# A change to a kernel

A Trainium2 kernel in raw Bass. Each change is traced through the code before it is run; then its result is given, and at the end why.

## The inputs

From the reference program:

~~~python
D_MODEL = 1024
BATCH = 1
SEQ = 256
DEPTH = 1
N_META = 16
POOL_WIDTH = D_MODEL // 2
POOL_WINDOWS = (2, 4, 8, 16)
POOL_GROUP = POOL_WIDTH // len(POOL_WINDOWS)
N_HEADS = 8
HEAD_DIM = 64
ATTN_WIDTH = N_HEADS * HEAD_DIM
Q_BLOCK = 128
RMS_EPS = 1e-6
IN_SIZES = (POOL_WIDTH, POOL_WIDTH, ATTN_WIDTH, ATTN_WIDTH, ATTN_WIDTH, ATTN_WIDTH, N_HEADS, D_MODEL, D_MODEL)
N_IN = 2 * POOL_WIDTH + 4 * ATTN_WIDTH + N_HEADS + 2 * D_MODEL
DEPTH_2 = 2
CHUNK = 64
EPS = 1e-6
N_A_LAYERS = DEPTH_2 // 2
N_B_LAYERS = DEPTH_2 - N_A_LAYERS
A_HEADS = 6
A_HEAD_DIM = 128
A_WIDTH = A_HEADS * A_HEAD_DIM
CONV_K = 4
B_HEADS = 6
QK_NOPE = 128
QK_ROPE = 64
V_HEAD = 128
Q_LORA = 256
KV_LORA = 256
B_WIDTH = B_HEADS * V_HEAD
ROPE_THETA = 10000.0
N_MEM = 256
MEM_HEADS = 4
MEM_HEAD_DIM = 64
MEM_WIDTH = MEM_HEADS * MEM_HEAD_DIM
D_FF = 2816
MIX_WIDTH = A_WIDTH + MEM_WIDTH
A_IN = 4 * A_WIDTH + 2 * A_HEADS + MEM_WIDTH
B_IN = Q_LORA + MEM_WIDTH
_drawn_inputs = setup_inputs
def setup_inputs(seed=0):
    out = dict(first_inputs(seed))
    for name, value in second_inputs(seed + 1).items():
        if name != "x":
            out[name + "_2"] = value
    return out
def setup_inputs(seed=0):
    import zlib
    import numpy as np
    out = dict(_drawn_inputs(seed))
    spreads = {}
    factors = {'norm_g': 4.756,
     'ffn1_norm_2': 4.481,
     'mix_norm_2': 3.507,
     'ffn2_norm_2': 5.605,
     'mem_norm_2': 8.0,
     'a_out_norm_2': 5.469,
     'b_q_norm_2': 8.0,
     'kv_in_norm_2': 8.0,
     'kv_lat_norm_2': 8.0,
     'final_norm_2': 2.814}
    for name, (base, spread) in spreads.items():
        noise = np.random.default_rng([zlib.crc32(name.encode()), seed]).standard_normal(out[name].shape)
        drawn = base * np.exp(spread * noise) if base else spread * noise
        out[name] = __import__('jax').numpy.asarray(drawn.astype(out[name].dtype))
    for name, factor in factors.items():
        out[name] = (out[name] * factor).astype(out[name].dtype)
    return out
~~~

## The kernel

This version passes the check below. Parts that the changes do not touch are left out, as marked.

~~~python
from contextlib import ExitStack
import numpy as np
import concourse.bass as bass
from concourse import mybir
F32 = mybir.dt.float32
F32R = mybir.dt.float32r
I32 = mybir.dt.int32
ALU = mybir.AluOpType
ACT = mybir.ActivationFunctionType
AX = mybir.AxisListType
P = 128
D = 1024
KC = D // P
SEQ = 256
META = 16
TOK = META + SEQ
# ... lines 17 to 19 left out
DH, DK = 6, 128
# ... lines 21 to 44 left out
RING = 4
UNIT = 11 * P
# ... lines 47 to 64 left out
def in_tile(t):
    return FIRST_TILE["in_a"] + (t if t < 3 else t + 1)
# ... lines 67 to 76 left out
C_CONV = C_POOL + 4
C_OUTG = C_CONV + 72
# ... lines 79 to 83 left out
C_INV = C_ALOG + 1
N_PARAM = C_INV + 1
LEVELS, GROUPS = 7, 2
K_ID = 0
K_ONE = K_ID + P
# ... lines 89 to 100 left out
FORGET, MEM_A, MEM_B, MLA, HEADS = 0, 8, 12, 16, 22
# ... lines 102 to 110 left out
def outputs_before(a):
    return (min(a, MLA) - MEM_A) // 2 + max(a - MLA, 0)
def program(nc, dram, out):
    with ExitStack() as ctx:
        def place(name, at, shape, dtype=F32):
            return (nc.alloc_sbuf_tensor_at(name, list(shape), dtype, offset=at),
                    (at + int(np.prod(shape[1:])) * 4 + 31) // 32 * 32)
        x, at = place("x", (nc.sbuf_base + 31) // 32 * 32, [P, KC, SEQ])
        xg, at = place("xg", at, [P, 2, KC, TOK], F32R)
        xg_hi, xg_lo = xg[:, 0], xg[:, 1]
        at_raw = at
        raw, at = place("raw", at, [P, RAW, 2, UNIT])
        w_hi, at = place("w_hi", at, [P, RING, UNIT], F32R)
        w_lo, at = place("w_lo", at, [P, RING, UNIT], F32R)
        acc, at = place("acc", at, [P, TOK])
        sq, at = place("sq", at, [P, 2, TOK])
        root, at = place("root", at, [P, TOK])
        rstd, at = place("rstd", at, [P, TOK])
        rstd_mem, at = place("rstd_mem", at, [P, SEQ])
        par, at = place("par", at, [P, N_PARAM])
        const, at = place("const", at, [P, N_CONST])
        mem_k, at = place("mem_k", at, [P, 2, 2, SEQ])
        mem_v, at = place("mem_v", at, [P, 2, 2, SEQ])
        scaled, _ = place("scaled", at - 4 * 4 * 2 * SEQ, [P, KC, SEQ])
# ... lines 135 to 141 stand in the diff
        mix_end = at
        spread_r, _ = place("spread_r", at, [P, 2, P])
        gate_n, at = place("gate_n", at, [P, 2, SEQ])
        gate_s, at = place("gate_s", at, [P, 2, SEQ])
        hid, at_kv = place("hid", at, [P, 2, SEQ])
        xk_hi, at = place("xk_hi", at_kv, [P, KC, SEQ], F32R)
        xk_lo, at = place("xk_lo", at, [P, KC, SEQ], F32R)
        assert at <= nc.sbuf_usable_end
        c_kv, at = place("c_kv", free0 + 10 * 4 * SEQ, [P, 2, SEQ])
        c_hi, at = place("c_hi", at, [P, 2, SEQ], F32R)
        c_lo, at = place("c_lo", at, [P, 2, SEQ], F32R)
        rot_k, at = place("rot_k", at, [P, 2, SEQ])
        k_nope, at = place("k_nope", at_kv, [P, 6, SEQ])
        k_rope, at = place("k_rope", at, [P, 2, SEQ])
        v_mla, at = place("v_mla", at, [P, 2, 6 * P])
        assert at <= nc.sbuf_usable_end
        qz, at_k1 = place("qz", free0, [P, 8, SEQ])
        k1, at = place("k1", at_k1, [P, 4, TOK])
        v1, at = place("v1", at, [P, 2, 4, 192])
        v_meta, at = place("v_meta", at, [P, 512])
        v_turn, at = place("v_turn", at, [P, 64])
        s_meta, at = place("s_meta", at, [P, 2, P])
        pt1, at = place("pt1", at, [P, 640])
        z_attn, at_z = place("z_attn", at, [P, 4, SEQ])
        turns4, _ = place("turns4", at, [P, 4, SEQ])
        z_pool, at_u = place("z_pool", at_z, [P, 4, SEQ])
        u1, at = place("u1", at_u, [P, 4, TOK])
# ... lines 169 to 171 left out
        y1, at = place("y1", at_y, [P, 4, SEQ])
        assert at <= nc.sbuf_usable_end
        x0, at = place("x0", at_g, [P, KC, TOK])
        wf = par[:, 0:184]
        wf_hi, at = place("wf_hi", at, [P, 184], F32R)
        wf_lo, at = place("wf_lo", at, [P, 184], F32R)
        assert at <= at_m
        s1, at = place("s1", at_g, [P, 8, N_MASK1])
        pool_tmp, at = place("pool_tmp", at, [P, 2, TOK])
        assert at <= at_m
        sq_in, _ = place("sq_in", at_m, [P, KC, TOK])
        cb, at = place("cb", at_m, [P, 8, TOK])
        bias, at = place("bias", at, [P, 2, N_MASK1])
        assert at <= nc.sbuf_usable_end
        lf, at = place("lf", at_z, [8, SEQ + META])
        lf2, at = place("lf2", at, [8, SEQ + META])
        c8, at = place("c8", at, [8, TOK])
        assert at <= at_u
        pos, at = place("pos", at_u, [P, SEQ], I32)
        ang, at = place("ang", at, [P, SEQ])
        turn, at = place("turn", at, [P, SEQ])
        assert at <= at_u + 4 * 4 * TOK
        pool_hi, at = place("pool_hi", free0, [P, 4, SEQ], F32R)
        pool_lo, at = place("pool_lo", at, [P, 4, SEQ], F32R)
        assert at <= at_k1
        y_hi, at = place("y_hi", at_u, [P, 8, SEQ], F32R)
        assert at <= at_g
        y_lo, at = place("y_lo", at_k1, [P, 8, SEQ], F32R)
        mem_hi, at = place("mem_hi", at_g, [P, KC, SEQ], F32R)
        mem_lo, at = place("mem_lo", at, [P, KC, SEQ], F32R)
        gated, at = place("gated", at_z, [P, 2, 512])
        merged, at = place("merged", at_y, [P, 2, SEQ])
        kqv, at = place("kqv", free0, [P, 18, SEQ])
        gate_a, at = place("gate_a", at, [P, DH, SEQ])
        qm_a, at_w = place("qm_a", at, [P, 2, SEQ])
        cx, at = place("cx", at_w, [P, 2, SEQ + 4])
        cy, at = place("cy", at, [P, 2, SEQ])
        csq, at_b = place("csq", at, [P, 4, SEQ])
        inv_x, at = place("inv_x", at_w, [P, GROUPS, 3, P])
# ... lines 211 to 220 stand in the diff
        om_a, _ = place("om_a", at_s, [P, 2, SEQ])
        spread, at_d = place("spread", at, [P, DH, SEQ])
        p_a, at_p = place("p_a", at, [P, 2, 512])
        pt_a, at_p = place("pt_a", at_p, [P, 512])
        assert at_p <= at_d
        dec, at = place("dec", at_d, [P, DH, SEQ])
        at_n = at + DH * SEQ * 4
        inv_f, at = place("inv_f", at_d, [P, GROUPS, 3, P])
# ... lines 229 to 235 stand in the diff
        a_t, at = place("a_t", at_a, [P, 2 * DH, P])
        assert at <= nc.sbuf_usable_end
        wba, at = place("wba", at_a, [P, 394])
        wba_hi, at = place("wba_hi", at, [P, 394], F32R)
        wba_lo, at = place("wba_lo", at, [P, 394], F32R)
        assert at <= nc.sbuf_usable_end
        tails = [at_raw + (i * UNIT + KC * P) * 4 for i in range(2 * RAW)]
        k_dec = [place(f"k_dec{i}", tails[i], [P, 3, P])[0] for i in range(2)]
        triangles = [place(f"triangles{i}", tails[2 + i], [P, n, P])[0] for i, n in enumerate((3, 3, 2))]
        cat_hi_a, at = place("cat_hi_a", free0, [P, 8, SEQ], F32R)
        cat_lo_a, at = place("cat_lo_a", at, [P, 8, SEQ], F32R)
        lat, at = place("lat", free0, [P, 2, SEQ])
        lat_hi, at = place("lat_hi", at, [P, 2, SEQ], F32R)
        lat_lo, at = place("lat_lo", at, [P, 2, SEQ], F32R)
        rot_s, at_s = place("rot_s", at, [P, 3, SEQ])
        qsq, _ = place("qsq", at, [P, 2, SEQ])
        cat_lo_b, at = place("cat_lo_b", at_s, [P, 8, SEQ], F32R)
        s_b, at = place("s_b", at, [P, 2, 512])
        pt_b, at = place("pt_b", at, [P, 512])
        qm_b, at = place("qm_b", at, [P, MEMH, SEQ])
        sq_b, _ = place("sq_b", at, [P, KC, SEQ])
        q_nope, at = place("q_nope", at, [P, 6, SEQ])
        q_rope, at = place("q_rope", at, [P, 3, SEQ])
        q_raw, _ = place("q_raw", at, [P, 3, SEQ])
        cat_hi_b, at = place("cat_hi_b", at, [P, 8, SEQ], F32R)
        assert at <= mix_end
        eps_c, one_c, half_c = small[:, 0:1], small[:, 1:2], small[:, 2:3]
# ... lines 263 to 266 left out
        ba_col = cols[:, 0:76].rearrange("p (c r) -> p c r", c=2)
        b_col, g_col = ba_col[:, :, 0:6], ba_col[:, :, 32:38]
        sums = cols[:, 80:104].rearrange("p (c h) -> p c h", c=2)
# ... lines 270 to 276 stand in the diff
            return ctx.enter_context(nc.semaphore(name))
# ... lines 278 to 280 left out
        evac = sem("evac")
        par_in, x_in, mem_in, pos_in, wba_in, const_in, mask_in = (
            sem(n) for n in ("par_in", "x_in", "mem_in", "pos_in", "wba_in", "const_in", "mask_in"))
# ... lines 284 to 289 left out
        xk_half, xk_ready = sem("xk_half"), sem("xk_ready")
# ... lines 291 to 297 stand in the diff
        scores_ready, rowmax_ready, exp_ready = sem("scores_ready"), sem("rowmax_ready"), sem("exp_ready")
        probs_ready, pt_ready, pt_copied = sem("probs_ready"), sem("pt_ready"), sem("pt_copied")
        heads_done, o_copied = sem("heads_done"), sem("o_copied")
# ... lines 301 to 315 left out
        gate_silu, tap_done = sem("gate_silu"), sem("tap_done")
# ... lines 317 to 319 left out
        rows_out, spread_in, last_ready, sums_ready, root_done, kv_ready, late_ready, vt_done, kt_done = (
# ... lines 321 to 333 stand in the diff
        scaled_ready, out_ready, stored = sem("scaled_ready"), sem("out_ready"), sem("stored")
        spread_ready, rows_ready = sem("spread_ready"), sem("rows_ready")
        ident = const[:, K_ID:K_ID + P]
        ones = const[:, K_ONE:K_ONE + P]
# ... lines 338 to 342 left out
        def piece(tensor, u, b, n=1):
            return tensor[:, u % RING, b * P:(b + n) * P]
# ... lines 345 to 355 left out
        def probs_t(a):
            return {"forget": pt1, "mem_a": pt_a}.get(kind(a), pt_b)
# ... lines 358 to 360 left out
        def joined_halves(which, t, i=0):
            return which != "b2" or t >= 2 or not isinstance(i, int)
        def chunks_of(j):
# ... lines 364 to 371 stand in the diff
            return main[3 - 3 * g]
# ... lines 373 to 376 left out
        def by_three(bank):
            return bank[:, 0:3 * P].rearrange("p (h n) -> p h n", h=3)
# ... lines 379 to 385 left out
        rec = (main[1], main[2], main[3], main[0])
# ... lines 387 to 395 left out
        def _(sp):
# ... lines 397 to 411 left out
            for j in range(2):
                half = slice(KC // 2 * j, KC // 2 * (j + 1))
# ... lines 414 to 432 left out
        def _(act):
            local = [0]
            def link(ins):
                local[0] += 1
                ins.then_inc(act_chain, 1)
                act.wait_ge(act_chain, local[0])
# ... lines 439 to 447 left out
            def slot(u, off=0):
                if u + RING < 2 * SLABS:
                    split_hi(u + RING, off)
# ... lines 451 to 490 left out
            for i in range(2):
                half = slice(i * KC * P // 2, (i + 1) * KC * P // 2)
                act.activation(w_hi[:, 0, half], raw[:, 0, 0, half], ACT.Copy).then_inc((half_hi, hi_ready)[i], 1)
            for u in range(1, RING + 2):
                if u < 3:
                    rows = slice((u - 1) * KC // 2, u * KC // 2)
                    act.activation(sq_in[:, rows, :], x0[:, rows, :], ACT.Square).then_inc(sq_ready, u)
# ... lines 498 to 500 left out
            for u in range(40):
# ... lines 502 to 509 left out
                if u == POOL_AT:
                    act.wait_ge(pool_taken, 4)
                    act.activation(y_hi[:, 0:4, :], y1[:, :, :], ACT.Copy).then_inc(y_hi_ready, 1)
                if 0 <= a - 1 < MEM_A:
                    copy_pt(a - 1)
                if u == 2:
                    act.wait_ge(f_ready, 1)
# ... lines 517 to 524 stand in the diff
                    act.wait_ge(ang_ready, 2)
# ... lines 526 to 539 left out
                if u == 22:
                    act.wait_ge(pt_ready, 9)
                    act.activation(pt1[:, 384:640], side[1][:, 0:256], ACT.Copy).then_inc(pt_copied, 1)
                    act.wait_ge(scores_ready, 8)
                    act.dma_start(mem_x[:, :, :], dram["mem"]).then_inc(mem_in, 16)
                if u == 23:
                    act.wait_ge(pooled_ready, 4)
                    act.activation(pool_hi[:, :, :], pooled[:, :, :], ACT.Copy).then_inc(pool_hi_ready, 1)
# ... lines 548 to 585 left out
            def residual(m, t, c, name, i, per):
                act.wait_ge(evac, t + m + 1 + i * per)
                row = m if isinstance(i, int) else i * per + m
# ... lines 589 to 595 left out
            def ffn(which):
# ... lines 597 to 607 left out
                def up(t, i=0):
# ... lines 609 to 623 left out
                    row = t if isinstance(i, int) else i * 4 + t
# ... lines 625 to 729 left out
            def copy_packed(g, level):
                act.wait_ge(first_ready, 2 * level - 1 + g)
                act.activation(inv_f[:, g, :, :], by_three(packed(g)), ACT.Copy).then_inc(f_copied, 1)
            for level in range(1, LEVELS):
                for g in range(GROUPS):
                    copy_packed(g, level)
                for g in range(GROUPS):
                    act.wait_ge(x_ready, 2 * level - 1 + g)
                    act.activation(inv_x[:, g, :, :], by_three(product(g)), ACT.Copy).then_inc(x_copied, 1)
            exps(MEM_A)
            for g in range(GROUPS):
                copy_packed(g, LEVELS)
# ... lines 742 to 782 stand in the diff
            root_of("kv", SEQ)
# ... lines 784 to 791 left out
            for t, tile in enumerate((FIRST_TILE["gu_b0"], FIRST_TILE["gu_b0_up"])):
# ... lines 793 to 796 left out
                act.activation(gate_s[:, t, :], gate_n[:, t, :], ACT.Silu).then_inc(silu_ready, 1)
                slot(u0 + 2 * t + 1)
                act.wait_ge(hid_ready, f * FT + t + 1)
                act.activation(h_hi[:, t, :], hid[:, t, :], ACT.Copy).then_inc(h_hi_ready, 1)
                if t == 0:
                    act.wait_ge(lat_done, 2)
                    act.activation(c_hi[:, :, :], c_kv[:, :, :], ACT.Copy).then_inc(lat_hi_ready, 1)
# ... lines 804 to 828 left out
            r0, out0 = first_unit("w_qrope"), first_unit("w_out_b")
# ... lines 830 to 883 left out
        def _(dve):
            local = [0]
            def link(ins):
                local[0] += 1
                ins.then_inc(dve_chain, 1)
                dve.wait_ge(dve_chain, local[0])
            def low(dst, src, hi):
                return dve.tensor_tensor(dst, src, hi.bitcast(F32), ALU.subtract)
# ... lines 892 to 897 left out
            def slot(u, off=0):
                if u + RING - 1 < 2 * SLABS:
                    split_lo(u + RING - 1, off)
            def unit_done(u, off=0):
                dve.wait_ge(unit_used, u + 1 + off)
# ... lines 903 to 990 left out
            def taken(dst, t, scale, rows=P, c=0):
                n = 1
                for s in dst.shape[1:]:
                    n *= s
                return dve.tensor_tensor(dst, main[t % 4][0:rows, c:c + n], scale, ALU.mult)
# ... lines 996 to 1241 left out
            def grams(h):
                bank = gram_bank(h)
                dve.wait_ge(decay_ready, h // 3 + 1)
                dve.wait_ge(gram, h + 1)
                for c in range(2):
                    dve.scalar_tensor_tensor(n_lo[:, h, c, :], bank[:, c * P:(c + 1) * P], k_rate[:, c, h:h + 1],
                                             dec[:, h, c * P:(c + 1) * P], ALU.mult, ALU.mult)
                dve.tensor_tensor(a_t[:, 2 * h:2 * h + 2, :], bank[:, SEQ:2 * SEQ].rearrange("p (c n) -> p c n", c=2),
                                  dec[:, h, :].rearrange("p (c n) -> p c n", c=2), ALU.mult).then_inc(n_ready, 1)
            def pack(g):
                dve.wait_ge(turned, g + 1)
                both = n_lo[:, heads_of(g), 0, :]
                dve.copy_predicated(both, causal.bitcast(I32).unsqueeze(1).to_broadcast([P, 3, P]),
                                    by_three(turn_bank(g))).then_inc(second_ready, 1)
                dve.wait_ge(second_ready, g + 1)
                dve.tensor_tensor(inv_c[:, g, :, :], both, level_mask(0), ALU.mult).then_inc(c_first, 1)
            def first_factor(g, level):
                dst = inv_d[:, g, :, :] if level < LEVELS else d_t[:, heads_of(g), 0, :]
                dve.wait_ge(joined, 2 * level - 1 + g)
                dve.tensor_tensor(dst, by_three(packed(g)), triangle(level), ALU.mult).then_inc(first_ready, 1)
# ... lines 1262 to 1265 left out
            def convolve(t, taps):
                for j in taps:
                    ins = dve.scalar_tensor_tensor(cy[:, t % 2, :], cx[:, t % 2, j:j + SEQ],
                                                   par[:, C_CONV + 4 * t + j:C_CONV + 4 * t + j + 1],
# ... lines 1270 to 1272 left out
                    elif j == 1:
# ... lines 1274 to 1280 stand in the diff
                    dve.wait_ge(evac, BA_TILE + 1)
                    dve.tensor_scalar(sp1[32:38, :], ba[32:38, :], par[32:38, C_DT:C_DT + 1], None, ALU.add)\
                       .then_inc(ba_dve, 1)
                unit_done(u0 + t)
                if t < 18:
                    if t >= 2:
                        dve.wait_ge(conv_done, t - 1)
                    taken(cx[:, t % 2, 3:3 + SEQ], in_tile(t), rstd[:, 0:SEQ]).then_inc(evac, 1)
                else:
                    taken(qm_a[:, t - 18, :] if t < 20 else gate_a[:, t - 20, :], in_tile(t),
                          rstd[:, 0:SEQ]).then_inc(evac, 1)
# ... lines 1292 to 1308 left out
                if t == 10:
# ... lines 1310 to 1312 left out
                    dve.reciprocal(b_col, b_col).then_inc(col_copied, 1)
# ... lines 1314 to 1325 left out
                if t == 16:
# ... lines 1327 to 1331 left out
                    dve.tensor_scalar(q_eps, sums[:, :, 6:12], EPS * DK, None, ALU.mult)
                    link(dve.tensor_tensor(k_neg, k_rate, e_g, ALU.mult))
                    dve.tensor_scalar(k_neg, k_neg, -1.0, None, ALU.mult)
# ... lines 1335 to 1351 stand in the diff
                        first_factor(g, level)
# ... lines 1353 to 1359 left out
            def by_heads(dst, bank, j, seen):
                dve.wait_ge(rec_pe, seen)
                dve.tensor_copy(dst[:, 3 * j:3 * j + 3], bank[:, 0:3 * P].rearrange("p (h n) -> p h n", h=3))\
                   .then_inc(rec_dve, 1)
# ... lines 1364 to 1367 left out
            for j in range(2):
# ... lines 1369 to 1375 stand in the diff
                for h in range(3 * j, 3 * j + 3):
# ... lines 1377 to 1415 stand in the diff
            t0, u0 = FIRST_TILE["lat"], first_unit("w_lat")
            slot(u0)
            make_rstd("kv", rstd, SEQ)
            begin_norm("kvlat")
            unit_done(u0)
            taken(c_kv[:, 0, :], t0, rstd[:, 0:SEQ]).then_inc(evac, 1)
            slot(u0 + 1)
            unit_done(u0 + 1)
            taken(c_kv[:, 1, :], t0 + 1, rstd[:, 0:SEQ]).then_inc(evac, 1)
# ... lines 1425 to 1430 left out
            taken(rot_k[:, 0, :], t0, rstd[:, 0:SEQ]).then_inc(evac, 1)
            u0, f = first_unit("w_gu_b0"), FFNS.index("b1")
            for t, tile in enumerate((FIRST_TILE["gu_b0"], FIRST_TILE["gu_b0_up"])):
                unit_done(u0 + 2 * t)
                taken(gate_n[:, t, :], tile, rstd[:, 0:SEQ]).then_inc(evac, 1)
# ... lines 1436 to 1506 left out
            r0, out0 = first_unit("w_qrope"), first_unit("w_out_b")
# ... lines 1508 to 1592 left out
        def _(gp):
            done = 0
            def link(ins):
                nonlocal done
                done += 1
                ins.then_inc(pool_chain, 1)
                gp.wait_ge(pool_chain, done)
# ... lines 1600 to 1657 left out
            gp.wait_ge(consts_set, 3)
            half = half_c.to_broadcast([P, 12]).rearrange("p (c h) -> p c h", c=2)
            gp.wait_ge(sums_ready, 1)
            gp.tensor_tensor(k_root, sums[:, :, 0:6], half, ALU.pow).then_inc(root_done, 1)
            for h in range(DH):
                gp.wait_ge(n_ready, h + 1)
                gp.tensor_tensor(a_t[:, 2 * h:2 * h + 2, :], a_t[:, 2 * h:2 * h + 2, :],
                                 causal.unsqueeze(1).to_broadcast([P, 2, P]), ALU.mult).then_inc(a_masked, 1)
            gp.wait_ge(late_ready, 1)
            gp.wait_ge(gram, DH)
# ... lines 1668 to 1670 left out
            for level in range(1, LEVELS):
                for g in range(GROUPS):
# ... lines 1673 to 1675 left out
                    else:
# ... lines 1677 to 1682 stand in the diff
            gp.wait_ge(evac, FIRST_TILE["in_b"] + 1)
# ... lines 1684 to 1687 left out
            gp.tensor_tensor(q_scale, q_var_c, half_c.to_broadcast([P, 2]), ALU.pow).then_inc(q_scaled, 1)
        @block.tensor
        def _(pe):
            def bank_of(t, off=0):
                if t >= 4:
                    pe.wait_ge(evac, t - 3 + off)
                return main[t % 4]
            def triple(dst, a_hi, a_lo, b_hi, b_lo, first, last):
                pe.matmul(dst, a_hi, b_hi, start=first, stop=False)
                pe.matmul(dst, a_lo, b_hi, start=False, stop=False)
                return pe.matmul(dst, a_hi, b_lo, start=False, stop=last)
            def unit_begin(u, off=0):
                pe.wait_ge(lo_ready, u + 1 + off)
            def unit_end(ins):
                ins.then_inc(unit_used, 1)
# ... lines 1703 to 1709 left out
            xs_hi, xs_lo = xg_hi[:, :, 0:SEQ], xg_lo[:, :, 0:SEQ]
# ... lines 1711 to 1963 left out
            def mix_out(name, hi, lo, ready):
                order = sorted(range(KC), key=lambda k: ready[k])
                for m in range(KC):
                    u, bank = first_unit("w_" + name) + m, bank_of(FIRST_TILE[name] + m)
                    unit_begin(u)
                    for n, k in enumerate(order):
                        if m == 0:
                            pe.wait_ge(cat_ready, ready[k])
# ... lines 1972 to 1986 left out
            def first_level(g):
                pe.wait_ge(evac, in_tile(22 + g) + 1)
# ... lines 1989 to 1995 stand in the diff
                if t == 2:
                    bank = bank_of(BA_TILE)
                    pe.wait_ge(small_lo, 2)
                    for k in range(KC):
                        w = slice(k * 38, k * 38 + P)
                        ins = triple(bank[:, 0:SEQ], wba_hi[:, w], wba_lo[:, w], xs_hi[:, k], xs_lo[:, k],
# ... lines 2002 to 2013 left out
                if t == 9:
                    pe.wait_ge(ba_dve, 2)
                    for c in range(2):
                        ins = pe.transpose(side[2][:, 38 * c:38 * (c + 1)], ba[:, c * P:(c + 1) * P],
                                           ident[0:38, 0:38])
                    ins.then_inc(ba_t, 1)
                if t == 13:
                    pe.wait_ge(csilu, 6)
                    for j in range(2):
                        if j == 1:
                            pe.wait_ge(col_copied, 3)
# ... lines 2025 to 2032 stand in the diff
                    elif h == 1:
# ... lines 2034 to 2043 left out
                if t in (19, 21, 23):
# ... lines 2045 to 2049 left out
                        pe.wait_ge(vt_done, j)
                    for i in range(4):
# ... lines 2052 to 2075 stand in the diff
                        pe.wait_ge(vt_done, 3)
# ... lines 2077 to 2088 left out
            def each(banks, parts, waits):
                for j in range(2):
                    for sem_, value in waits[j]:
                        pe.wait_ge(sem_, value)
                    for h in range(3 * j, 3 * j + 3):
                        dst = banks[j][:, (h - 3 * j) * P:(h - 3 * j + 1) * P]
# ... lines 2095 to 2101 stand in the diff
            for g in range(GROUPS):
# ... lines 2103 to 2105 left out
            turn_probs(MEM_A)
# ... lines 2107 to 2113 stand in the diff
                 (((rec_dve, 1),), ((rec_dve, 2),)))
# ... lines 2115 to 2117 left out
            each(rec[0:2], [(lambda h: d_t[:, h, 1, :], lambda h: rhs1[:, h, :])],
                 (((rec_dve, 7),), ((rec_dve, 10),)))
# ... lines 2120 to 2163 stand in the diff
                    ins = out_rows(m, (2 * j, 2 * j + 1))
                    if j == 2:
                        unit_end(ins)
            for m in range(3, KC):
                unit_begin(out0 + m)
                bank = bank_of(tile0 + m)
# ... lines 2170 to 2249 left out
            out0 = first_unit("w_out_b")
# ... lines 2251 to 2396 left out
    for which, gu, down in (("a1", v["ffn1_w_gu_2"][0], v["ffn1_w_down_2"][0]),
                            ("a2", v["ffn2_w_gu_2"][0], v["ffn2_w_down_2"][0]),
                            ("b1", v["ffn1_w_gu_2"][1], v["ffn1_w_down_2"][1]),
                            ("b2", v["ffn2_w_gu_2"][1], v["ffn2_w_down_2"][1])):
# ... lines 2401 to 2436 left out
    par = np.zeros((P, N_PARAM), np.float32)
# ... lines 2438 to 2477 left out
~~~

## The check

Each version is built for the chip and then run in the instruction-level simulator with its race detector on. The run must end, and the outputs must be finite and agree with the reference within bounds. A version can fail by a data race, a semaphore race, a deadlock, NaN or inf, wrong values, a read of memory that it has not written, or a refusal by the build. The simulator fills memory that was never written with NaN and refuses most reads of bytes that still belong to an earlier tile.

## Change 1, to the kernel above

~~~diff
--- before.py
+++ after.py
@@ -135,7 +135,6 @@
         cos, at = place("cos", at, [P, SEQ])
         sin, at = place("sin", at, [P, SEQ])
         small, at = place("small", at, [P, 96])
-        ident_r, at = place("ident_r", at, [24, 24], F32R)
         free0 = at
         h_both, at = place("h_both", free0, [P, 2, FT, SEQ], F32R)
         h_hi, h_lo = h_both[:, 0], h_both[:, 1]
@@ -211,10 +210,8 @@
         inv_c, at = place("inv_c", at, [P, GROUPS, 3, P])
         rhs1, at_l = place("rhs1", at_w, [P, DH, P])
         vn1, at_l = place("vn1", at_l, [P, DH, P])
-        rows_lo, at_l = place("rows_lo", at_l, [24, SEQ], F32R)
         assert max(at, at_l) <= at_b
         ba, at_c = place("ba", at_b, [38, SEQ])
-        rows_hi, _ = place("rows_hi", at_b, [24, SEQ], F32R)
         cols, at_s = place("cols", at_c, [P, 256])
         sp1, at = place("sp1", at_s, [38, SEQ])
         sp2, at = place("sp2", at, [38, SEQ])
@@ -229,7 +226,7 @@
         inv_d, at = place("inv_d", at, [P, GROUPS, 3, P])
         d_t, at = place("d_t", at, [P, DH, 2, P])
         assert at <= at_n
-        o_a, _ = place("o_a", at_d, [P, DH, SEQ])
+        o_t, _ = place("o_t", at_d, [P, 2, DH, P])
         n_lo, at_a = place("n_lo", at_n, [P, DH, 2, P])
         state, at = place("state", at_n, [P, DH, P])
         vn0, at = place("vn0", at, [P, DH, P])
@@ -270,7 +267,8 @@
         k_rate, k_root, kv_scale, k_neg, e_g, q_eps, o_sum = (
             cols[:, a:a + 12].rearrange("p (c h) -> p c h", c=2) for a in (104, 116, 128, 140, 152, 164, 208))
         g_last = cols[:, 184:190]
-        o_inv = cols[:, 220:232]
+        o_inv = cols[:, 220:232].rearrange("p (c h) -> p c h", c=2)
+        o_square = cols[:, 232:244].rearrange("p (c h) -> p c h", c=2)
         main = [ctx.enter_context(nc.psum_tensor(f"main{i}", [P, 512], F32)) for i in range(4)]
         side = [ctx.enter_context(nc.psum_tensor(f"side{i}", [P, 512], F32)) for i in range(4)]
         def sem(name):
@@ -291,7 +289,7 @@
         k_taken, v_taken = sem("k_taken"), sem("v_taken")
         ss_ready, root_ready, rstd_ready = sem("ss_ready"), sem("root_ready"), sem("rstd_ready")
         dve_chain, act_chain, pool_chain = sem("dve_chain"), sem("act_chain"), sem("pool_chain")
-        consts_set, ident_ready = sem("consts_set"), sem("ident_ready")
+        consts_set = sem("consts_set")
         small_hi, small_lo, extra_done = sem("small_hi"), sem("small_lo"), sem("extra_done")
         col_ready, col_copied = sem("col_ready"), sem("col_copied")
         f_ready, f_act, c_ready = sem("f_ready"), sem("f_act"), sem("c_ready")
@@ -321,13 +319,15 @@
             sem(n) for n in ("rows_out", "spread_in", "last_ready", "sums_ready", "root_done", "kv_ready",
                              "late_ready", "vt_done", "kt_done"))
         o_root_done, o_inv_ready = sem("o_root_done"), sem("o_inv_ready")
+        o_reduced, o_rooted = sem("o_reduced"), sem("o_rooted")
         turned_v, turned_k = sem("turned_v"), sem("turned_k")
         c_masked, x_ready, x_copied, joined, f_copied, first_ready, turned, second_ready = (
             sem(n) for n in ("c_masked", "x_ready", "x_copied", "joined", "f_copied", "first_ready", "turned",
                              "second_ready"))
         c_first, triangles_in, q_decayed = sem("c_first"), sem("triangles_in"), sem("q_decayed")
         rec_pe, rec_act, rec_dve = sem("rec_pe"), sem("rec_act"), sem("rec_dve")
-        og_pe, og_act, og_dve = sem("og_pe"), sem("og_act"), sem("og_dve")
+        o_squared, o_summed, o_early, o_turned, o_gated = (
+            sem(n) for n in ("o_squared", "o_summed", "o_early", "o_turned", "o_gated"))
         cat_hi_ready, cat_ready = sem("cat_hi_ready"), sem("cat_ready")
         lat_done, lat_hi_ready, lat_ready = sem("lat_done"), sem("lat_hi_ready"), sem("lat_ready")
         rope_ready = sem("rope_ready")
@@ -364,8 +364,8 @@
             return [0, 1] if j == 0 else [j + 1] if j < KC - 1 else []
         def pool_tile(g):
             return side[g // 2][:, g % 2 * SEQ:(g % 2 + 1) * SEQ]
-        def scale_bank(j):
-            return side[j]
+        def turned_bank(j):
+            return (side[0], side[3], side[1])[j]
         def gram_bank(h):
             return (side[3], side[1], side[0])[h % 3]
         def packed(g):
@@ -517,8 +517,6 @@
                     link(act.activation(lf2[:, :], lf[:, :], ACT.Abs))
                     link(act.activation(lf2[:, :], lf2[:, :], ACT.Exp, scale=-1.0))
                     act.activation(lf2[:, :], lf2[:, :], ACT.Ln, bias=one_c[0:8, :]).then_inc(f_act, 1)
-                    act.wait_ge(const_in, 16)
-                    act.activation(ident_r[:, :], ident[0:24, 0:24], ACT.Copy).then_inc(ident_ready, 1)
                 if u == 10:
                     act.wait_ge(ang_ready, 1)
                     act.activation(cos[:, :], ang[:, :], ACT.Sin).then_inc(trig, 1)
@@ -742,41 +740,47 @@
             def new_values(dst, j, seen):
                 act.wait_ge(rec_pe, seen)
                 act.activation(dst[:, 3 * j:3 * j + 3, :], rec[j][:, 0:3 * P], ACT.Copy).then_inc(rec_act, 1)
-            def square_outputs(c):
-                o_c = o_a[:, :, c * P:(c + 1) * P]
+            def square_outputs(c, j):
+                heads = slice(3 * j, 3 * j + 3)
                 if c == 0:
-                    for j in range(2):
-                        ins = act.activation(k_dec[j][:, :, :], o_c[:, 3 * j:3 * j + 3, :], ACT.Square)
+                    act.wait_ge(rec_dve, 3 + j)
+                    ins = act.activation(k_dec[j][:, :, :], o_t[:, 0, heads, :], ACT.Square)
                 else:
-                    ins = act.activation(rhs1[:, :, :], o_c, ACT.Square)
-                ins.then_inc(og_act, 1)
+                    act.wait_ge(rec_pe, 11 + j)
+                    ins = act.activation(rhs1[:, heads, :], by_three(rec[2 + j]), ACT.Square)
+                ins.then_inc(o_squared, 1)
             new_values(vn0, 0, 1)
             new_values(vn0, 1, 2)
-            slot(u0 + 25)
             exps(MEM_A + 1)
             copy_pt(MEM_A)
-            act.wait_ge(rec_dve, 4)
-            square_outputs(0)
+            for j in range(2):
+                square_outputs(0, j)
             exps(MEM_A + 2)
             copy_pt(MEM_A + 1)
             new_values(vn1, 0, 9)
             new_values(vn1, 1, 10)
             exps(MEM_A + 3)
             copy_pt(MEM_A + 2)
-            act.wait_ge(rec_dve, 12)
-            square_outputs(1)
+            act.activation(root[:, 0:1], one_c, ACT.Sqrt, bias=eps_c)
+            for j in range(2):
+                square_outputs(1, j)
+            act.wait_ge(o_summed, 2)
+            act.activation(o_inv[:, 1, :], o_sum[:, 1, :], ACT.Sqrt).then_inc(o_root_done, 1)
             copy_pt(MEM_A + 3)
+            def gate(j):
+                pair = slice(2 * j, 2 * j + 2)
+                act.activation(gate_a[:, pair, :], gate_a[:, pair, :], ACT.Silu).then_inc(gate_silu, 1)
+            gate(0)
             act.wait_ge(o_copied, outputs_before(MEM_B))
             act.activation(cat_hi_a[:, 6:8, :], om_a[:, :, :], ACT.Copy).then_inc(cat_hi_ready, 1)
-            act.wait_ge(og_dve, 1)
-            act.activation(o_inv, cols[:, 208:220], ACT.Sqrt).then_inc(o_root_done, 1)
+            gate(1)
+            slot(u0 + 25)
             act.wait_ge(evac, in_tile(25) + 1)
             for j in range(3):
-                pair = slice(2 * j, 2 * j + 2)
-                act.activation(gate_a[:, pair, :], gate_a[:, pair, :], ACT.Silu).then_inc(gate_silu, 1)
-            for j in range(3):
-                act.wait_ge(og_dve, 2 + 2 * (j + 1))
-                act.activation(cat_hi_a[:, 2 * j:2 * j + 2, :], o_a[:, 2 * j:2 * j + 2, :], ACT.Copy)\
+                if j == 1:
+                    gate(2)
+                act.wait_ge(o_gated, j + 1)
+                act.activation(cat_hi_a[:, 2 * j:2 * j + 2, :], gate_a[:, 2 * j:2 * j + 2, :], ACT.Copy)\
                    .then_inc(cat_hi_ready, 1)
             mix_out("out_a", "ffn_a2")
             ffn("a2")
@@ -1274,7 +1278,7 @@
                         link(ins)
                     else:
                         ins.then_inc(tap_done, 1)
-            for t in range(26):
+            for t in range(25):
                 if t == 3:
                     dve.wait_ge(extra_done, 2)
                     taken(ba[:, :], BA_TILE, rstd[0:38, 0:SEQ], 38).then_inc(evac, 1)
@@ -1335,17 +1339,15 @@
                 if t == 18:
                     dve.wait_ge(root_done, 1)
                     dve.tensor_tensor(kv_scale, k_root, b_col, ALU.mult).then_inc(kv_ready, 1)
-                if t >= 18 and t - 18 < DH:
-                    grams(t - 18)
-                if t in (23, 24):
-                    pack(t - 23)
-                if t == 24:
+                if 18 <= t < 21:
+                    grams(2 * (t - 18))
+                    grams(2 * (t - 18) + 1)
+                if t in (21, 22):
+                    pack(t - 21)
+                if t == 23:
                     dve.wait_ge(triangles_in, 3 * 16)
                     for g in range(GROUPS):
                         first_factor(g, 1)
-            def split_rows(n):
-                link(dve.tensor_copy(rows_hi[0:n, :], side[3][0:n, 256:512]))
-                return low(rows_lo[0:n, :], side[3][0:n, 256:512], rows_hi[0:n, :])
             for level in range(1, LEVELS):
                 if level > 1:
                     for g in range(GROUPS):
@@ -1369,7 +1371,7 @@
                 by_heads(state, rec[2 + j], j, 3 + j)
             normalise(MEM_A + 1)
             for j in range(2):
-                by_heads(o_a[:, :, 0:P], rec[j], j, 5 + j)
+                by_heads(o_t[:, 0], rec[j], j, 5 + j)
             row_maxima(MEM_A + 2)
             for j in range(2):
                 dve.wait_ge(rec_pe, 7 + j)
@@ -1377,39 +1379,50 @@
                     dve.scalar_tensor_tensor(rhs1[:, h, :], rec[2 + j][:, (h - 3 * j) * P:(h - 3 * j + 1) * P],
                                              k_neg[:, 1, h:h + 1], kqv[:, 12 + h, P:SEQ], ALU.mult, ALU.add)\
                        .then_inc(rec_dve, 1)
+            def sum_outputs(c):
+                for j in range(2):
+                    dve.wait_ge(o_squared, 2 * c + j + 1)
+                    squares = rhs1[:, 3 * j:3 * j + 3, :] if c else k_dec[j][:, :, :]
+                    ins = dve.tensor_reduce(o_square[:, c, 3 * j:3 * j + 3], squares, AX.X, ALU.add)
+                    ins.then_inc(o_reduced, 1)
+                dve.wait_ge(o_reduced, 2 * c + 2)
+                dve.scalar_tensor_tensor(o_sum[:, c, :], o_square[:, c, :], 1.0 / DK, q_eps[:, c, :], ALU.mult, ALU.add)\
+                   .then_inc(o_summed, 1)
             normalise(MEM_A + 2)
             row_maxima(MEM_A + 3)
+            sum_outputs(0)
             slot(u0 + 24)
             take_output(om_a[:, 0, :], MEM_A + 1)
             normalise(MEM_A + 3)
             slot(u0 + 25)
+            sum_outputs(1)
+            dve.wait_ge(o_root_done, 1)
+            dve.reciprocal(o_inv[:, 1, :], o_inv[:, 1, :]).then_inc(o_inv_ready, 1)
+            dve.wait_ge(o_inv_ready, 1)
             for j in range(2):
-                by_heads(o_a[:, :, P:SEQ], rec[2 + j], j, 11 + j)
+                heads = slice(3 * j, 3 * j + 3)
+                dve.tensor_tensor(o_t[:, 1, heads, :], by_three(rec[2 + j]),
+                                  o_inv[:, 1, heads].unsqueeze(2).to_broadcast([P, 3, P]), ALU.mult).then_inc(rec_dve, 1)
             take_output(om_a[:, 1, :], MEM_A + 3)
+            def gated_output(j):
+                pair = gate_a[:, 2 * j:2 * j + 2, :]
+                dve.wait_ge(o_turned, j + 1)
+                dve.wait_ge(gate_silu, j + 1)
+                dve.scalar_tensor_tensor(pair, turned_bank(j)[:, :].rearrange("p (h n) -> p h n", h=2),
+                                         par[:, C_OUTG:C_OUTG + 1], pair, ALU.mult, ALU.mult).then_inc(o_gated, 1)
+            def output_lo(j):
+                dve.wait_ge(cat_hi_ready, 2 + j)
+                low(cat_lo_a[:, 2 * j:2 * j + 2, :], gate_a[:, 2 * j:2 * j + 2, :], cat_hi_a[:, 2 * j:2 * j + 2, :])\
+                    .then_inc(cat_ready, 1)
+            gated_output(0)
             dve.wait_ge(cat_hi_ready, 1)
             low(cat_lo_a[:, 6:8, :], om_a[:, :, :], cat_hi_a[:, 6:8, :]).then_inc(cat_ready, 1)
-            dve.wait_ge(og_pe, 1)
-            dve.scalar_tensor_tensor(o_sum, side[3][:, 0:12].rearrange("p (c h) -> p c h", c=2), 1.0 / DK, q_eps,
-                                     ALU.mult, ALU.add).then_inc(og_dve, 1)
-            dve.wait_ge(o_root_done, 1)
-            dve.reciprocal(o_inv, o_inv).then_inc(o_inv_ready, 1)
-            dve.wait_ge(og_pe, 2)
-            split_rows(6).then_inc(og_dve, 1)
-            def output_lo(j):
-                dve.wait_ge(cat_hi_ready, 2 + j)
-                low(cat_lo_a[:, 2 * j:2 * j + 2, :], o_a[:, 2 * j:2 * j + 2, :], cat_hi_a[:, 2 * j:2 * j + 2, :])\
-                    .then_inc(cat_ready, 1)
-            for j in range(3):
-                pair = o_a[:, 2 * j:2 * j + 2, :]
-                dve.wait_ge(og_pe, 3 + j)
-                dve.scalar_tensor_tensor(pair, pair, par[:, C_OUTG:C_OUTG + 1],
-                                         scale_bank(j)[:, :].rearrange("p (h n) -> p h n", h=2), ALU.mult, ALU.mult)\
-                   .then_inc(og_dve, 1)
-                if j > 0:
-                    output_lo(j - 1)
-                dve.wait_ge(gate_silu, j + 1)
-                dve.wait_ge(og_dve, 3 + 2 * j)
-                dve.tensor_tensor(pair, pair, gate_a[:, 2 * j:2 * j + 2, :], ALU.mult).then_inc(og_dve, 1)
+            unit_done(u0 + 25)
+            taken(gate_a[:, 5, :], in_tile(25), rstd[:, 0:SEQ]).then_inc(evac, 1)
+            gated_output(1)
+            output_lo(0)
+            gated_output(2)
+            output_lo(1)
             output_lo(2)
             mix_out("out_a", "ffn_a2")
             ffn("a2")
@@ -1677,6 +1690,11 @@
                         gp.wait_ge(x_ready, 2 * (level - 1) - 1 + g)
                     gp.tensor_tensor(inv_c[:, g, :, :], n_lo[:, heads_of(g), 0, :], level_mask(level), ALU.mult)\
                       .then_inc(c_masked, 1)
+            gp.wait_ge(o_summed, 1)
+            gp.tensor_tensor(o_inv[:, 0, :], o_sum[:, 0, :], half[:, 0, :], ALU.pow).then_inc(o_rooted, 1)
+            gp.wait_ge(o_rooted, 1)
+            gp.tensor_tensor(o_t[:, 0], o_t[:, 0], o_inv[:, 0, :].unsqueeze(2).to_broadcast([P, DH, P]),
+                             ALU.mult).then_inc(o_early, 1)
             gp.wait_ge(evac, FIRST_TILE["krope"] + 1)
             gp.memset(k_rope[64:P, 0, :], 0.0).then_inc(cleared, 1)
             gp.memset(k_rope[0:64, 1, :], 0.0).then_inc(cleared, 1)
@@ -1989,7 +2007,7 @@
                 pe.matmul(by_three(packed(g)), ident, ident.unsqueeze(1).to_broadcast([P, 3, P]), start=True, stop=True)
                 pe.wait_ge(c_first, g + 1)
                 three(packed(g), lambda i: inv_c[:, g, i, :], lambda i: ident, False).then_inc(joined, 1)
-            for t in range(25):
+            for t in range(24):
                 project(u0 + t, bank_of(in_tile(t))[:, 0:SEQ], xs_hi, xs_lo, 0, XG0["mix_a"] if t == 0 else None)
                 if t == 0:
                     norm_sum("mix_a")
@@ -2025,8 +2043,7 @@
                         for i in range(3):
                             ins = pe.transpose(side[1 + j][:, i * P:(i + 1) * P], kqv[:, 3 * j + i, 0:P], ident)
                         ins.then_inc(turned_k, 1)
-                if t >= 17 and t - 17 < DH:
-                    h = t - 17
+                for h in {17: (0,), 18: (1, 2), 19: (3,), 20: (4, 5)}.get(t, ()):
                     bank = gram_bank(h)
                     if h == 0:
                         pe.wait_ge(sums_ready, 1)
@@ -2052,24 +2069,19 @@
                         ins = pe.transpose(side[2][:, i * P:(i + 1) * P],
                                            kqv[:, 12 + 2 * j + i // 2, i % 2 * P:(i % 2 + 1) * P], ident)
                     ins.then_inc(turned_v, 1)
-                if t == 22:
+                if t == 21:
                     pe.wait_ge(n_ready, 4)
                     turn(0, lambda i: n_lo[:, i, 1, :], turn_bank(0))
-                if t == 24:
+                if t == 22:
                     pe.wait_ge(n_ready, 6)
                     turn(1, lambda i: n_lo[:, i, 1, :], turn_bank(1))
-            unit_begin(u0 + 25)
+            unit_begin(u0 + 24)
             for k in range(KC):
                 if k in (0, KC // 2):
                     first_level(k // (KC // 2))
-                ins = triple(bank_of(in_tile(25))[:, 0:SEQ], piece(w_hi, u0 + 25, k), piece(w_lo, u0 + 25, k),
+                ins = triple(bank_of(in_tile(24))[:, 0:SEQ], piece(w_hi, u0 + 24, k), piece(w_lo, u0 + 24, k),
                              xs_hi[:, k], xs_lo[:, k], k == 0, k == KC - 1)
             unit_end(ins)
-            def along_rows(dst, row, n=24):
-                pick = ident_r[0:n, row:row + 1].to_broadcast([n, P])
-                pe.matmul(dst, pick, rows_hi[0:n, :], start=True, stop=False)
-                return pe.matmul(dst, pick, rows_lo[0:n, :], start=False, stop=True)
-            pe.wait_ge(ident_ready, 1)
             for level in range(1, LEVELS):
                 for g in range(GROUPS):
                     if level == 1 and g == 1:
@@ -2095,7 +2107,7 @@
                         for n, (lhs, rhs) in enumerate(parts):
                             ins = pe.matmul(dst, lhs(h), rhs(h), start=n == 0, stop=n == len(parts) - 1)
                     ins.then_inc(rec_pe, 1)
-            pe.wait_ge(evac, in_tile(25) + 1)
+            pe.wait_ge(evac, in_tile(24) + 1)
             pe.wait_ge(exp_ready, 2 * (MEM_A + 1))
             each(rec[0:2], [(lambda h: d_t[:, h, 0, :], lambda h: kqv[:, 12 + h, 0:P])],
                  (((first_ready, 2 * LEVELS - 1),), ((first_ready, 2 * LEVELS),)))
@@ -2107,7 +2119,7 @@
             pe.wait_ge(second_ready, 2 * LEVELS + 2)
             each(rec[2:4], [(lambda h: k_dec[h // 3][:, h % 3, :], lambda h: vn0[:, h, :])],
                  (((rec_act, 1),), ((rec_act, 2),)))
-            each(rec[0:2], [(lambda h: vn0[:, h, :], lambda h: a_t[:, 2 * h, :])],
+            each(rec[0:2], [(lambda h: a_t[:, 2 * h, :], lambda h: vn0[:, h, :])],
                  (((a_masked, 3),), ((a_masked, DH),)))
             scores(MEM_A + 2)
             each(rec[2:4], [(lambda h: kqv[:, h, P:SEQ], lambda h: state[:, h, :])],
@@ -2120,44 +2132,40 @@
             outputs(MEM_A + 1)
             turn_probs(MEM_A + 2)
             pe.wait_ge(q_decayed, 1)
-            each(rec[2:4], [(lambda h: vn1[:, h, :], lambda h: a_t[:, 2 * h + 1, :]),
-                             (lambda h: state[:, h, :], lambda h: kqv[:, 6 + h, P:SEQ])],
+            each(rec[2:4], [(lambda h: a_t[:, 2 * h + 1, :], lambda h: vn1[:, h, :]),
+                             (lambda h: kqv[:, 6 + h, P:SEQ], lambda h: state[:, h, :])],
                  (((rec_act, 3),), ((rec_act, 4),)))
+            def last_gate(ks):
+                for k in ks:
+                    ins = triple(main[in_tile(25) % 4][:, 0:SEQ], piece(w_hi, u0 + 25, k), piece(w_lo, u0 + 25, k),
+                                 xs_hi[:, k], xs_lo[:, k], k == 0, k == KC - 1)
+                return ins
             outputs(MEM_A + 2)
             turn_probs(MEM_A + 3)
+            unit_begin(u0 + 25)
+            last_gate(range(KC // 2))
             outputs(MEM_A + 3)
-            for c in range(2):
-                pe.wait_ge(og_act, c + 1)
-                for h in range(DH):
-                    squares = rhs1[:, h, :] if c else k_dec[h // 3][:, h % 3, :]
-                    ins = pe.matmul(side[3][:, c * DH + h:c * DH + h + 1], squares, ones[:, 0:1],
-                                    start=True, stop=True)
-            ins.then_inc(og_pe, 1)
+            pe.wait_ge(o_early, 1)
+            for j in range(3):
+                if j < 2:
+                    pe.wait_ge(rec_dve, 11 + j)
+                for h in (2 * j, 2 * j + 1):
+                    for c in range(2):
+                        at_c = h % 2 * SEQ + c * P
+                        ins = pe.transpose(turned_bank(j)[:, at_c:at_c + P], o_t[:, c, h, :], ident)
+                ins.then_inc(o_turned, 1)
+            unit_end(last_gate(range(KC // 2, KC)))
             out0, tile0 = first_unit("w_out_a"), FIRST_TILE["out_a"]
             def out_rows(m, ks):
                 for k in ks:
                     ins = triple(out_bank[m][:, 0:SEQ], piece(w_hi, out0 + m, k), piece(w_lo, out0 + m, k),
                                  cat_hi_a[:, k], cat_lo_a[:, k], k == 6, k == 5)
                 return ins
-            pe.wait_ge(rec_dve, 12)
             out_bank = [bank_of(tile0 + m) for m in range(3)]
             pe.wait_ge(cat_ready, 1)
-            unit_begin(out0)
-            out_rows(0, (6, 7))
-            pe.wait_ge(o_inv_ready, 1)
-            for c in range(2):
-                ins = pe.transpose(side[3][0:6, 256 + c * P:256 + (c + 1) * P], cols[:, 220 + 6 * c:226 + 6 * c], ident)
-            ins.then_inc(og_pe, 1)
-            unit_begin(out0 + 1)
-            out_rows(1, (6, 7))
-            pe.wait_ge(og_dve, 2)
-            pe.wait_ge(o_copied, outputs_before(MEM_B))
-            for j in range(3):
-                bank = scale_bank(j)
-                along_rows(bank[:, 0:SEQ], 2 * j, 6)
-                along_rows(bank[:, SEQ:2 * SEQ], 2 * j + 1, 6).then_inc(og_pe, 1)
-            unit_begin(out0 + 2)
-            out_rows(2, (6, 7))
+            for m in range(3):
+                unit_begin(out0 + m)
+                out_rows(m, (6, 7))
             for j in range(3):
                 pe.wait_ge(cat_ready, 2 + j)
                 for m in range(3):
~~~

### Trace

1. Hunks in order.
- `ident_r`, `rows_lo` and `rows_hi` leave the SBUF map.
- `o_a` `[P, DH, SEQ]` becomes `o_t` `[P, 2, DH, P]` at `at_d`. `o_inv` is viewed as `(c h)`, and `o_square` takes `cols[:, 232:244]`.
- Semaphores: `ident_ready` and `og_*` go. `o_reduced`, `o_rooted`, `o_squared`, `o_summed`, `o_early`, `o_turned` and `o_gated` come.
- `scale_bank` (side 0, 1, 2) becomes `turned_bank` (side 0, 3, 1).
- ACT: squares per group of three heads, a dummy Sqrt, gates moved, `slot(u0 + 25)` moved later.
- DVE: the loop stops at tile 24, grams go two per trip, `pack` moves to 21 and 22, `first_factor` to 23, and the output tail is new.
- Pool: scales `o_t[:, 0]`.
- PE: the loop stops at 24 trips, grams and turns move earlier, matmul operands swap, `last_gate` is split, transposes replace the row broadcasts.

2. Space for `o_t`. It takes 2*6*128*4 = 6144 bytes from `at_d`. `inv_f` is bytes 0 to 3072, `inv_d` 3072 to 6144, `d_t` the next 6144, up to `at_n` (`at_d` + 12288). Does `o_t` cut into `d_t`, still read for `rhs1`? No. `o_t[:, 0]` is exactly `inv_f`, and its first write waits for `rec_pe` 5, behind all PE reads of `inv_f`. `o_t[:, 1]` lies on `inv_d`, also finished. In `cols` (256 wide) 232 to 244 touches no printed view, and `o_square` is written before it is read.

3. Operand swap. A matmul is `lhsT.T @ rhs`. With `a_t[n, m]` stationary and `vn0[n, v]` moving, the result is `[m, v]`: tokens on partitions. The state term has `kqv[6+h]` `[dk, m]` against `state` `[dk, v]`, also `[m, v]`. Both members of the last pair are swapped. A sum over the free axis is then the sum over v, and `[P, 3, P]` reduces to `[P, 3]`. The old ones-matmul also gave `[m, 1]` per c and h, so `q_eps[:, c, :]` still matches.

4. Counts of `rec_pe`: the six `each` calls give 1-2, 3-4, 5-6, 7-8, 9-10, 11-12. `rec_dve`: state 1-2, `o_t[:, 0]` 3-4, six `rhs1` operations 5-10, scaled `o_t[:, 1]` 11-12. ACT waits `rec_dve, 3 + j` before squaring chunk 0 and `rec_pe, 11 + j` before chunk 1. These agree. Squares overwrite `k_dec[j]`, whose PE readers ended at `rec_pe` 4, before 5. Squares into `rhs1` follow its reader at 9-10.

5. PSUM sharing of `rec[2 + j]`: ACT reads it for Square, DVE reads it for the scaling. The Trainium skill, on PSUM, says even two reads by different engines in one bank collide. `sum_outputs(1)` waits `o_squared` 3 and 4 before DVE touches either bank, so all ACT reads are done.

6. `sum_outputs`: `o_reduced` reaches 2, then 4, and the waits are `2 * c + 2`. `o_summed` becomes 1, then 2, both from DVE. Pool waits 1, ACT waits 2. Pool computes `pow` with `half`, the exponent that forms `k_root` and `q_scale`, scale factors by name and use, so a reciprocal root; chunk 1 uses Sqrt plus `reciprocal`. `o_rooted` stands between Pool's two dependent operations, as the GPSIMD page asks where another core wrote. Pool overwrites `o_t[:, 0]` after ACT's squares, through `o_squared` to `o_summed`. All Pool operands are in SBUF.

7. The dummy `root[:, 0:1]` write uses `one_c` and `eps_c`, giving a finite value. Earlier readers of `root` for this block finished long before, and `root_of` rewrites it later.

8. `last_gate` writes `main[in_tile(25) % 4]`. `packed(0)` is `main[3]` and `packed(1)` is `main[0]`, guarded by evacuation of tiles 22 and 23, so tile 25 falls in `main[2]`, which is `rec[1]`. Its last reader is `new_values(vn1, 1, 10)`, `rec_act` 4, which the final `each` has waited for. That final `each` writes `main[3]` and `main[0]`, so the split accumulation in `main[2]` is undisturbed by the transposes in side banks.

9. Output banks: `out_bank` follows in 3, 0, 1. Banks 3 and 0 were read by DVE until `rec_dve` 11 and 12; the explicit wait is gone, but the transpose loop waits for both. Bank 1 ended at `rec_act` 3. For m = 3, `bank_of` waits for tile 25's evacuation, which DVE performs before `gated_output(1)`.

10. Transposes: pair j = 1 uses heads 2 and 3, and head 3 belongs to the second group; the wait there is `rec_dve` 12. Offset `h % 2 * SEQ + c * P` yields `[v, head, token]`, as `gated_output` reads it. Chunk 0 waits `o_early`. Are side 0, 3 and 1 free? Scores and turned probabilities were consumed before `outputs(MEM_A + 3)`. The old `o_copied` wait stood before writes to side 0, 1 and 2; the new set has no side 2. Which bank `outputs` uses is in a left-out line. Printed lines show no output in banks 0, 1 or 3, and the point remains open.

11. Liveness of the tail. DVE: `gated_output(0)` needs `gate(0)`, issued before ACT's `o_copied` wait. `cat_hi_ready` 1 follows `take_output`. `unit_done(u0 + 25)` needs PE's second half, which depends on `o_early`, `rec_dve` 12 and `copy_pt(MEM_A + 3)`, none of them behind `slot(u0 + 25)` on ACT. `gate(1)` precedes that slot. `gate(2)` follows the evacuation and precedes the `o_gated` 2 wait; DVE reaches `gated_output(2)` after `output_lo(0)`, whose `cat_hi_ready` 2 ACT gives with j = 0. `o_gated` is 1, 2, 3 and `cat_ready` ends at 4. No cycle. ACT's wait for `o_summed` 2 sits before `copy_pt(MEM_A + 3)`, but `sum_outputs(1)` needs ACT's squares (`o_squared` 3 and 4), issued before that wait, and, ahead of it on DVE, the probabilities' normalisation, not that copy.

12. Earlier phase. PE grams: h0 at t = 17, h1-2 at 18, h3 at 19, h4-5 at 20; DVE consumes 0-1, 2-3, 4-5 at 18, 19, 20. PE `turn(0)` at 21 waits `n_ready` 4, made at DVE t = 19; `turn(1)` at 22 waits 6, made at t = 20. `pack` at 21 and 22 follows. `first_factor` at DVE t = 23 waits `joined`, which needs evacuation of tile 23, done earlier in the same trip, and `c_first` 2. ACT's timing for `decay_ready` and its slot 24 is left out; nothing printed closes a loop.

13. Overlays: `cat_hi_a[:, 6:8]` covers `kqv[6:8]`, last read in the final `each`, before the output copies ACT waits for. `gate_a[:, 5, :]` is written before `gate(2)`. No use of `rows_hi`, `ident_r` or `og_*` is left in the printed lines.

14. Weighing: counts, orientation and lifetimes agree. The riskiest new access is the transpose into side 0, 3 and 1 without the `o_copied` wait; the new bank choice avoids side 2 and `pt_copied` covers the probabilities, though the output bank is unseen. Second is the earlier gram schedule. The forecast is that the version passes.

Verdict before the run: it passes the check (chance of passing: 77 in 100).

### Result

The version passed the check.

## Why change 1 passed

A near version failed with a semaphore race:

~~~text
SemaphoreRace: DVE (I-4582) increments semaphore 216:o_inv_ready from 1 to 2 and is not ordered after Pool (I-6618)'s wait for it >= 1, which can be met by Pool (I-6616) (incremented it to 1) and also by this update: on hardware the wait may pass after either.
~~~

From that version to this one:

~~~diff
--- before.py
+++ after.py
@@ -320,5 +320,5 @@
                              "late_ready", "vt_done", "kt_done"))
         o_root_done, o_inv_ready = sem("o_root_done"), sem("o_inv_ready")
-        o_reduced = sem("o_reduced")
+        o_reduced, o_rooted = sem("o_reduced"), sem("o_rooted")
         turned_v, turned_k = sem("turned_v"), sem("turned_k")
         c_masked, x_ready, x_copied, joined, f_copied, first_ready, turned, second_ready = (
@@ -1399,5 +1399,5 @@
             dve.wait_ge(o_root_done, 1)
             dve.reciprocal(o_inv[:, 1, :], o_inv[:, 1, :]).then_inc(o_inv_ready, 1)
-            dve.wait_ge(o_inv_ready, 2)
+            dve.wait_ge(o_inv_ready, 1)
             for j in range(2):
                 heads = slice(3 * j, 3 * j + 3)
@@ -1692,6 +1692,6 @@
                       .then_inc(c_masked, 1)
             gp.wait_ge(o_summed, 1)
-            gp.tensor_tensor(o_inv[:, 0, :], o_sum[:, 0, :], half[:, 0, :], ALU.pow).then_inc(o_inv_ready, 1)
-            gp.wait_ge(o_inv_ready, 1)
+            gp.tensor_tensor(o_inv[:, 0, :], o_sum[:, 0, :], half[:, 0, :], ALU.pow).then_inc(o_rooted, 1)
+            gp.wait_ge(o_rooted, 1)
             gp.tensor_tensor(o_t[:, 0], o_t[:, 0], o_inv[:, 0, :].unsqueeze(2).to_broadcast([P, DH, P]),
                              ALU.mult).then_inc(o_early, 1)
~~~

Pool and DVE each finish one half of `o_inv`, at times that nothing orders. Pool raises `o_sum[:, 0, :]` to a power and then scales `o_t[:, 0]`; DVE takes the reciprocal of `o_inv[:, 1, :]` and then scales `rec[2 + j]`. Each engine waits for its own earlier result.

The easiest place to break is the semaphore for those two self-waits. In the near version both increments went to `o_inv_ready`. Pool waited for >= 1, and the message names Pool (I-6616) raising it to 1 and DVE (I-4582) raising it from 1 to 2, not ordered after Pool (I-6618)'s wait. Either increment could meet that wait, so it did not prove that the `pow` was done.

Here Pool uses `.then_inc(o_rooted, 1)` and `gp.wait_ge(o_rooted, 1)`, while `o_inv_ready` has one printed increment, DVE's reciprocal, and `dve.wait_ge(o_inv_ready, 1)`. Each wait has one possible source. The deciding rule comes from the message: a wait must not be one that a second increment, ordered neither after the wait nor after the increments that the wait counted, can meet. DVE no longer waits for Pool, which is sound because its scaling reads only `o_inv[:, 1, heads]`; PE gets Pool's half through `pe.wait_ge(o_early, 1)`.

On a chip. No chip run of this version is shown, and a pass in the simulator leaves that open.

The trace in hindsight. Step 6 came nearest to the deciding point: it placed `o_rooted` between Pool's two dependent operations, but never examined `o_inv_ready` as DVE's separate counter or asked who else could increment either one. Steps 4, 5, 9 and 11 close the real risks of counts, bank sharing and liveness.

The pass settles, for the simulator, the bank doubt left open in step 10 and the left-out decay timing in step 12. Step 7's "finished long before" and step 14's "`pt_copied` covers the probabilities" rested on unprinted lines; step 6 took the exponent in `half` from its use elsewhere.

To carry over. When a change splits one result between two engines that each wait for their own part, list every increment of each semaphore waited on and check that no unordered increment from the other engine can meet the wait.
